# First full version of a two-layer hybrid-attention trunk (MLA, forgetting, block-sparse, differential and memory heads, then a convolution-gated FFN) with split float32r matmuls

A Trainium2 kernel in Tile, reviewed for correctness before it was run.

## The reference

~~~python
import math
import jax
import jax.numpy as jnp
from jax import lax
import numpy as np
D_MODEL = 1024
BATCH = 1
SEQ = 512
DEPTH = 2
MEM_LEN = 256
N_HEADS_GROUP = 4
HEAD_DIM = 64
GROUP_WIDTH = N_HEADS_GROUP * HEAD_DIM
N_GROUPS = 5
MIX_WIDTH = N_GROUPS * GROUP_WIDTH
MLA_Q_RANK = 192
MLA_KV_RANK = 128
MLA_NOPE_DIM = 64
MLA_ROPE_DIM = 32
MLA_QK_DIM = MLA_NOPE_DIM + MLA_ROPE_DIM
DIFF_QK_DIM = HEAD_DIM // 2
ROPE_THETA = 500000.0
ROT_MOBA = HEAD_DIM // 4
ROT_DIFF = DIFF_QK_DIM // 4
POS_OFFSET_MAX = 8192
MOBA_BLOCK = 256
MOBA_TOPK = 3
MOBA_Q_CHUNK = 64
Q_BLOCK = 128
D_FF = ((8 * D_MODEL // 3 + 127) // 128) * 128
CONV_WIDTH = 3
EPS = 1e-6
NEG_INF = -1e30
IN_SIZES = (MLA_Q_RANK, MLA_KV_RANK, MLA_ROPE_DIM,
            3 * GROUP_WIDTH, N_HEADS_GROUP,
            3 * GROUP_WIDTH,
            3 * GROUP_WIDTH,
            GROUP_WIDTH)
D_IN = sum(IN_SIZES)
kernel_name = "hybrid_parallel_heads_mla_fox_moba_diff"
def _rms_norm(x, g):
    xf = x.astype(jnp.float32)
    y = xf * lax.rsqrt(jnp.mean(xf * xf, axis=-1, keepdims=True) + EPS)
    return (y * g.astype(jnp.float32)).astype(x.dtype)
def _heads(t, n):
    b, s, w = t.shape
    return t.reshape(b, s, n, w // n).transpose(0, 2, 1, 3)
def _merge(t):
    b, h, s, d = t.shape
    return t.transpose(0, 2, 1, 3).reshape(b, s, h * d)
def _split_pairs(t):
    b, s, _ = t.shape
    return t.reshape(b, s, N_HEADS_GROUP, 2, DIFF_QK_DIM).transpose(3, 0, 2, 1, 4)
def _rope_tables(positions, rot):
    inv = ROPE_THETA ** (-jnp.arange(0, rot, 2, dtype=jnp.float32) / rot)
    ang = positions.astype(jnp.float32)[:, None, :, None] * inv
    return jnp.cos(ang), jnp.sin(ang)
def _rope(x, cos, sin):
    rot = 2 * cos.shape[-1]
    xr = x[..., :rot].astype(jnp.float32)
    x1, x2 = xr[..., :rot // 2], xr[..., rot // 2:]
    r = jnp.concatenate([x1 * cos - x2 * sin, x1 * sin + x2 * cos], axis=-1).astype(x.dtype)
    return jnp.concatenate([r, x[..., rot:]], axis=-1)
def _causal_mask(start, n_q, n_k):
    return jnp.arange(n_k)[None, :] <= (start + jnp.arange(n_q))[:, None]
def _sweep(block_fn, seq, block):
    out = lax.map(block_fn, jnp.arange(seq // block))
    nb, b, h, q, d = out.shape
    return out.transpose(1, 2, 0, 3, 4).reshape(b, h, nb * q, d)
def _dense_causal_attention(q, k, v, scale, log_decay=None):
    seq = q.shape[2]
    def block(i):
        start = i * Q_BLOCK
        qb = lax.dynamic_slice_in_dim(q, start, Q_BLOCK, axis=2)
        s = jnp.einsum('bhqd,bhkd->bhqk', qb, k).astype(jnp.float32) * scale
        if log_decay is not None:
            cq = lax.dynamic_slice_in_dim(log_decay, start, Q_BLOCK, axis=2)
            s = s + (cq[..., :, None] - log_decay[..., None, :])
        s = jnp.where(_causal_mask(start, Q_BLOCK, seq), s, NEG_INF)
        p = jax.nn.softmax(s, axis=-1).astype(v.dtype)
        return jnp.einsum('bhqk,bhkd->bhqd', p, v)
    return _sweep(block, seq, Q_BLOCK)
def _diff_causal_attention(q1, q2, k1, k2, v, lam, scale):
    seq = q1.shape[2]
    def block(i):
        start = i * Q_BLOCK
        mask = _causal_mask(start, Q_BLOCK, seq)
        def probs(q, k):
            qb = lax.dynamic_slice_in_dim(q, start, Q_BLOCK, axis=2)
            s = jnp.einsum('bhqd,bhkd->bhqk', qb, k).astype(jnp.float32) * scale
            return jax.nn.softmax(jnp.where(mask, s, NEG_INF), axis=-1)
        p = (probs(q1, k1) - lam * probs(q2, k2)).astype(v.dtype)
        return jnp.einsum('bhqk,bhkd->bhqd', p, v)
    return _sweep(block, seq, Q_BLOCK)
def _moba_attention(q, k, v, scale):
    b, h, seq, d = q.shape
    nb = -(-seq // MOBA_BLOCK)
    pad = nb * MOBA_BLOCK - seq
    kp = jnp.pad(k, ((0, 0), (0, 0), (0, pad), (0, 0)))
    vp = jnp.pad(v, ((0, 0), (0, 0), (0, pad), (0, 0)))
    kb = kp.reshape(b, h, nb, MOBA_BLOCK, d)
    vb = vp.reshape(b, h, nb, MOBA_BLOCK, d)
    k_mean = jnp.mean(kb, axis=3)
    gate = jnp.einsum('bhsd,bhnd->bhsn', q, k_mean).astype(jnp.float32)
    q_blk = jnp.arange(seq) // MOBA_BLOCK
    past = jnp.arange(nb)[None, :] < q_blk[:, None]
    gate = jnp.where(past, gate, NEG_INF)
    topk = min(MOBA_TOPK, nb)
    _, sel = lax.top_k(gate, topk)
    sel_ok = sel < q_blk[:, None]
    bi = jnp.arange(b)[:, None, None, None]
    hi = jnp.arange(h)[None, :, None, None]
    n_sel = topk * MOBA_BLOCK
    def chunk(i):
        start = i * MOBA_Q_CHUNK
        qc = lax.dynamic_slice_in_dim(q, start, MOBA_Q_CHUNK, axis=2)
        idx = lax.dynamic_slice_in_dim(sel, start, MOBA_Q_CHUNK, axis=2)
        ok = lax.dynamic_slice_in_dim(sel_ok, start, MOBA_Q_CHUNK, axis=2)
        kg = kb[bi, hi, idx]
        vg = vb[bi, hi, idx]
        s_past = jnp.einsum('bhqd,bhqnkd->bhqnk', qc, kg).astype(jnp.float32) * scale
        s_past = jnp.where(ok[..., None], s_past, NEG_INF).reshape(b, h, MOBA_Q_CHUNK, n_sel)
        own = (start // MOBA_BLOCK) * MOBA_BLOCK
        k_own = lax.dynamic_slice_in_dim(kp, own, MOBA_BLOCK, axis=2)
        v_own = lax.dynamic_slice_in_dim(vp, own, MOBA_BLOCK, axis=2)
        s_own = jnp.einsum('bhqd,bhkd->bhqk', qc, k_own).astype(jnp.float32) * scale
        causal = (own + jnp.arange(MOBA_BLOCK))[None, :] <= (start + jnp.arange(MOBA_Q_CHUNK))[:, None]
        s_own = jnp.where(causal, s_own, NEG_INF)
        p = jax.nn.softmax(jnp.concatenate([s_past, s_own], axis=-1), axis=-1).astype(v.dtype)
        p_past = p[..., :n_sel].reshape(b, h, MOBA_Q_CHUNK, topk, MOBA_BLOCK)
        return (jnp.einsum('bhqnk,bhqnkd->bhqd', p_past, vg)
                + jnp.einsum('bhqk,bhkd->bhqd', p[..., n_sel:], v_own))
    return _sweep(chunk, seq, MOBA_Q_CHUNK)
def _memory_attention(q, k, v, scale):
    s = jnp.einsum('bhqd,bhmd->bhqm', q, k).astype(jnp.float32) * scale
    p = jax.nn.softmax(s, axis=-1).astype(v.dtype)
    return jnp.einsum('bhqm,bhmd->bhqd', p, v)
def _causal_dwconv(h, w, bias):
    seq = h.shape[1]
    hp = jnp.pad(h, ((0, 0), (CONV_WIDTH - 1, 0), (0, 0)))
    y = bias
    for j in range(CONV_WIDTH):
        y = y + w[j] * hp[:, j:j + seq]
    return y
def setup_inputs(seed: int = 0) -> dict:
    key = jax.random.key(seed)
    ks = iter(jax.random.split(key, 40))
    L = DEPTH
    def nrm(shape, scale):
        return scale * jax.random.normal(next(ks), shape, jnp.float32)
    def gain(shape):
        return 1.0 + 0.05 * jax.random.normal(next(ks), shape, jnp.float32)
    x = nrm((BATCH, SEQ, D_MODEL), 1.0)
    mem = nrm((BATCH, MEM_LEN, D_MODEL), 1.0)
    offset = jax.random.randint(next(ks), (BATCH, 1), 0, POS_OFFSET_MAX, dtype=jnp.int32)
    positions = offset + jnp.arange(SEQ, dtype=jnp.int32)[None, :]
    return {
        "x": x,
        "mem": mem,
        "positions": positions,
        "attn_norm": gain((L, D_MODEL)),
        "ffn_norm": gain((L, D_MODEL)),
        "mem_norm": gain((L, D_MODEL)),
        "w_in": nrm((L, D_MODEL, D_IN), D_MODEL ** -0.5),
        "mla_cq_norm": gain((L, MLA_Q_RANK)),
        "mla_ckv_norm": gain((L, MLA_KV_RANK)),
        "mla_w_uq": nrm((L, MLA_Q_RANK, N_HEADS_GROUP * MLA_QK_DIM), MLA_Q_RANK ** -0.5),
        "mla_w_ukv": nrm((L, MLA_KV_RANK, N_HEADS_GROUP * (MLA_NOPE_DIM + HEAD_DIM)), MLA_KV_RANK ** -0.5),
        "mla_q_norm": gain((L, MLA_QK_DIM)),
        "mla_k_norm": gain((L, MLA_QK_DIM)),
        "fox_b_f": 3.0 + 0.5 * jax.random.normal(next(ks), (L, N_HEADS_GROUP), jnp.float32),
        "fox_q_norm": gain((L, HEAD_DIM)),
        "fox_k_norm": gain((L, HEAD_DIM)),
        "moba_q_norm": gain((L, HEAD_DIM)),
        "moba_k_norm": gain((L, HEAD_DIM)),
        "diff_lambda": nrm((L, 4, DIFF_QK_DIM), 0.1),
        "diff_q_norm": gain((L, DIFF_QK_DIM)),
        "diff_k_norm": gain((L, DIFF_QK_DIM)),
        "diff_sub_norm": gain((L, HEAD_DIM)),
        "mem_w_kv": nrm((L, D_MODEL, 2 * GROUP_WIDTH), D_MODEL ** -0.5),
        "mem_q_norm": gain((L, HEAD_DIM)),
        "mem_k_norm": gain((L, HEAD_DIM)),
        "w_o": nrm((L, MIX_WIDTH, D_MODEL), MIX_WIDTH ** -0.5),
        "ffn_w_gate": nrm((L, D_MODEL, D_FF), D_MODEL ** -0.5),
        "ffn_w_up": nrm((L, D_MODEL, D_FF), D_MODEL ** -0.5),
        "ffn_conv_w": nrm((L, CONV_WIDTH, D_FF), CONV_WIDTH ** -0.5),
        "ffn_conv_b": nrm((L, D_FF), 0.02),
        "ffn_w_down": nrm((L, D_FF, D_MODEL), D_FF ** -0.5),
    }
def reference(x, mem, positions, attn_norm, ffn_norm, mem_norm, w_in,
              mla_cq_norm, mla_ckv_norm, mla_w_uq, mla_w_ukv, mla_q_norm, mla_k_norm,
              fox_b_f, fox_q_norm, fox_k_norm,
              moba_q_norm, moba_k_norm,
              diff_lambda, diff_q_norm, diff_k_norm, diff_sub_norm,
              mem_w_kv, mem_q_norm, mem_k_norm,
              w_o, ffn_w_gate, ffn_w_up, ffn_conv_w, ffn_conv_b, ffn_w_down):
    bsz, seq, _ = x.shape
    R = MLA_ROPE_DIM
    cos_a, sin_a = _rope_tables(positions, MLA_ROPE_DIM)
    cos_c, sin_c = _rope_tables(positions, ROT_MOBA)
    cos_d, sin_d = _rope_tables(positions, ROT_DIFF)
    split_at = np.cumsum(IN_SIZES)[:-1].tolist()
    for l in range(DEPTH):
        xn = _rms_norm(x, attn_norm[l])
        h = xn @ w_in[l]
        cq, ckv, kr, fox_qkv, fox_f, moba_qkv, diff_qkv, mem_q = jnp.split(h, split_at, axis=-1)
        q_a = _heads(_rms_norm(cq, mla_cq_norm[l]) @ mla_w_uq[l], N_HEADS_GROUP)
        kv_a = _heads(_rms_norm(ckv, mla_ckv_norm[l]) @ mla_w_ukv[l], N_HEADS_GROUP)
        gq, gk = mla_q_norm[l], mla_k_norm[l]
        q_a = jnp.concatenate([_rope(_rms_norm(q_a[..., :R], gq[:R]), cos_a, sin_a),
                               _rms_norm(q_a[..., R:], gq[R:])], axis=-1)
        k_nope = _rms_norm(kv_a[..., :MLA_NOPE_DIM], gk[R:])
        k_rope = _rope(_rms_norm(kr[:, None], gk[:R]), cos_a, sin_a)
        k_a = jnp.concatenate([jnp.broadcast_to(k_rope, k_nope.shape[:-1] + (R,)), k_nope], axis=-1)
        o_a = _dense_causal_attention(q_a, k_a, kv_a[..., MLA_NOPE_DIM:], MLA_QK_DIM ** -0.5)
        q_b, k_b, v_b = [_heads(t, N_HEADS_GROUP) for t in jnp.split(fox_qkv, 3, axis=-1)]
        log_f = jax.nn.log_sigmoid(fox_f.astype(jnp.float32) + fox_b_f[l].astype(jnp.float32))
        decay = jnp.cumsum(log_f, axis=1).transpose(0, 2, 1)
        o_b = _dense_causal_attention(_rms_norm(q_b, fox_q_norm[l]), _rms_norm(k_b, fox_k_norm[l]),
                                      v_b, HEAD_DIM ** -0.5, decay)
        q_c, k_c, v_c = [_heads(t, N_HEADS_GROUP) for t in jnp.split(moba_qkv, 3, axis=-1)]
        q_c = _rope(_rms_norm(q_c, moba_q_norm[l]), cos_c, sin_c)
        k_c = _rope(_rms_norm(k_c, moba_k_norm[l]), cos_c, sin_c)
        o_c = _moba_attention(q_c, k_c, v_c, HEAD_DIM ** -0.5)
        dq, dk, dv = jnp.split(diff_qkv, 3, axis=-1)
        q_d = _rope(_rms_norm(_split_pairs(dq), diff_q_norm[l]), cos_d, sin_d)
        k_d = _rope(_rms_norm(_split_pairs(dk), diff_k_norm[l]), cos_d, sin_d)
        lam_vec = diff_lambda[l].astype(jnp.float32)
        lam_init = 0.8 - 0.6 * math.exp(-0.3 * l)
        lam = (jnp.exp(jnp.sum(lam_vec[0] * lam_vec[1]))
               - jnp.exp(jnp.sum(lam_vec[2] * lam_vec[3])) + lam_init)
        o_d = _diff_causal_attention(q_d[0], q_d[1], k_d[0], k_d[1], _heads(dv, N_HEADS_GROUP),
                                     lam, DIFF_QK_DIM ** -0.5)
        o_d = _rms_norm(o_d, diff_sub_norm[l]) * (1.0 - lam_init)
        q_e = _rms_norm(_heads(mem_q, N_HEADS_GROUP), mem_q_norm[l])
        mem_kv = _rms_norm(mem, mem_norm[l]) @ mem_w_kv[l]
        k_e, v_e = [_heads(t, N_HEADS_GROUP) for t in jnp.split(mem_kv, 2, axis=-1)]
        o_e = _memory_attention(q_e, _rms_norm(k_e, mem_k_norm[l]), v_e, HEAD_DIM ** -0.5)
        mixed = jnp.concatenate([_merge(o_a), _merge(o_b), _merge(o_c), _merge(o_d), _merge(o_e)], axis=-1)
        x = x + mixed @ w_o[l]
        xn = _rms_norm(x, ffn_norm[l])
        gate = _causal_dwconv(xn @ ffn_w_gate[l], ffn_conv_w[l], ffn_conv_b[l])
        x = x + (jax.nn.silu(gate) * (xn @ ffn_w_up[l])) @ ffn_w_down[l]
    return x
_drawn_inputs = setup_inputs
def setup_inputs(seed=0):
    import zlib
    import numpy as np
    out = dict(_drawn_inputs(seed))
    spreads = {}
    factors = {'mem_norm': 8.0,
     'mla_cq_norm': 8.0,
     'mla_ckv_norm': 6.832,
     'mla_q_norm': 8.0,
     'mla_k_norm': 8.0,
     'fox_q_norm': 7.371,
     'fox_k_norm': 7.363,
     'moba_q_norm': 8.0,
     'moba_k_norm': 8.0,
     'mem_q_norm': 8.0,
     'mem_k_norm': 8.0,
     'ffn_conv_b': 4.05}
    for name, (base, spread) in spreads.items():
        noise = np.random.default_rng([zlib.crc32(name.encode()), seed]).standard_normal(out[name].shape)
        drawn = base * np.exp(spread * noise) if base else spread * noise
        out[name] = jnp.asarray(drawn.astype(out[name].dtype))
    for name, factor in factors.items():
        out[name] = (out[name] * factor).astype(out[name].dtype)
    return out
~~~

## The kernel

A first version; none has passed the check yet.

The kernel runs both layers of the trunk on one core, with the residual stream, the normalised activations and the rotary tables held in SBUF. Most matmul operands that need near-fp32 accuracy are split into a rounded float32r high part and a float32r remainder, and in most of these matmuls three products accumulate in PSUM. Attention is done per pair of heads, with value tiles padded by a zero gap so that both heads share one output bank. The FFN runs in two halves of eleven feature blocks, and the down projection uses all eight PSUM banks so that the next normalisation can start one token block at a time.

~~~python
import math
from contextlib import ExitStack
import concourse.bass as bass
import concourse.tile as tile
from concourse import mybir
from concourse._compat import with_exitstack
F32 = mybir.dt.float32
F32R = mybir.dt.float32r
I32 = mybir.dt.int32
AF = mybir.ActivationFunctionType
OP = mybir.AluOpType
AX = mybir.AxisListType
L = 2
D = 1024
KD = D // 128
S = 512
NT = S // 128
M = 256
DFF = 2816
NF = DFF // 128
EPS = 1e-6
NEG = -1e30
BIG = 3.0e38
NPAIR = 2
HALF_F = NF // 2
BLK = 6
INV_FREQ = [1.0, 0.44036659598350525, 0.1939227432012558, 0.08539710193872452,
            0.03760603070259094, 0.016560440883040428, 0.007292664609849453,
            0.0032114461064338684, 0.0014142135623842478, 0.0006227724370546639,
            0.00027424818836152554, 0.00012076973507646471, 5.3182957344688475e-05,
            2.34199997066753e-05, 1.0313385246263351e-05, 4.541670477919979e-06]
SM = {}
_o = 0
for _n, _w in (("mla_q", 96), ("mla_k", 96), ("fox_q", 64), ("fox_k", 64), ("moba_q", 64),
               ("moba_k", 64), ("diff_q", 32), ("diff_k", 32), ("mem_q", 64), ("mem_k", 64),
               ("b_f", 4), ("lam", 128)):
    SM[_n] = (_o, _o + _w)
    _o += _w
SM_W = _o
@with_exitstack
def trunk(ctx: ExitStack, tc: tile.TileContext, x_in, mem, pos, norms, sm, cols, conv,
          win_mla, win_pair, win_mem, mkv, uq, ukv, w_o, gu, w_down, out):
    nc = tc.nc
    V, A, P, T = nc.vector, nc.scalar, nc.gpsimd, nc.tensor
    const = ctx.enter_context(tc.tile_pool(name="const", bufs=1))
    sb = ctx.enter_context(tc.tile_pool(name="sb", bufs=1))
    ps = ctx.enter_context(tc.tile_pool(name="ps", bufs=2, space=bass.MemoryType.PSUM))
    BUFS = {"ws": 2, "wh": 6, "wl": 6, "qk": 4, "pt": 4, "v": 2, "mx": 2, "e": 4, "R": 1,
            "hr": 3, "qn": 2, "sq": 2, "st": 6}
    def sbt(shape, tag, dtype=F32):
        return sb.tile(shape, dtype, name=tag + "_t", tag=tag, bufs=BUFS[tag])
    def bank(tag):
        return ps.tile([128, 512], F32, name=tag + "_p", tag=tag, bufs=2)
    def f32(ap):
        return ap.bitcast(F32)
    jp = sbt([128, 128], "sq", I32)
    P.iota(jp, pattern=[[1, 128]], base=0, channel_multiplier=-1)
    ident = const.tile([128, 128], F32, name="ident")
    V.tensor_scalar(ident, jp, 0.0, None, op0=OP.is_equal)
    mask = const.tile([128, 512], F32, name="mask")
    P.memset(mask[:, :384], 0.0)
    V.tensor_scalar(mask[:, 384:], jp, 0.0, NEG, op0=OP.is_gt, op1=OP.mult)
    upto = const.tile([128, 128], F32, name="upto")
    V.tensor_scalar(upto, jp, 0.0, None, op0=OP.is_ge)
    ones = const.tile([128, 128], F32, name="ones")
    P.memset(ones, 1.0)
    blk = const.tile([128, 128], F32R, name="blk")
    P.memset(f32(blk), 0.0)
    P.memset(f32(blk[0:64, 0:64]), 1.0)
    P.memset(f32(blk[64:128, 64:128]), 1.0)
    mhalf = const.tile([128, 16], F32, name="mhalf")
    P.memset(mhalf, -0.5)
    eps_t = const.tile([128, 1], F32, name="eps_t")
    P.memset(eps_t, EPS)
    x = const.tile([128, NT, D], F32, name="x")
    xh = const.tile([128, KD, S], F32R, name="xh")
    xl = const.tile([128, KD, S], F32R, name="xl")
    cc = const.tile([128, NT, 2, 16], F32, name="cc")
    ss = const.tile([128, NT, 2, 16], F32, name="ss")
    krope = const.tile([128, NT, 32], F32, name="krope")
    xr = x_in.rearrange("(t p) d -> t p d", p=128)
    for t in range(NT):
        nc.sync.dma_start(x[:, t, :], xr[t])
    pi32 = const.tile([128, NT], I32, name="pi32")
    nc.sync.dma_start(pi32, pos)
    pf = const.tile([128, NT], F32, name="pf")
    V.tensor_copy(pf, pi32)
    inv = sbt([128, 16], "st")
    for i, f in enumerate(INV_FREQ):
        P.memset(inv[:, i:i + 1], f)
    ang = sbt([128, NT, 16], "hr")
    for t in range(NT):
        V.tensor_scalar(ang[:, t, :], inv, pf[:, t:t + 1], None, op0=OP.mult)
    MAGIC = 12582912.0
    C1 = 6.28125
    C2 = 0.0019350051879882812
    C3 = 2.0 * math.pi - C1 - C2
    kk = sbt([128, NT, 16], "hr")
    V.tensor_scalar(kk, ang, 1.0 / (2.0 * math.pi), MAGIC, op0=OP.mult, op1=OP.add)
    V.tensor_scalar(kk, kk, MAGIC, None, op0=OP.subtract)
    for c in (C1, C2, C3):
        V.scalar_tensor_tensor(ang, kk, -c, ang, op0=OP.mult, op1=OP.add)
    V.tensor_scalar(ang, ang, 3.1415925, -3.1415925, op0=OP.min, op1=OP.max)
    A.activation(ss[:, :, 1, :], ang, AF.Sin)
    V.scalar_tensor_tensor(kk, ang, -1.0, ang, op0=OP.mult, op1=OP.max)
    V.tensor_scalar(kk, kk, -1.0, math.pi / 2.0, op0=OP.mult, op1=OP.add)
    A.activation(cc[:, :, 0, :], kk, AF.Sin)
    V.tensor_copy(cc[:, :, 1, :], cc[:, :, 0, :])
    V.tensor_scalar(ss[:, :, 0, :], ss[:, :, 1, :], -1.0, None, op0=OP.mult)
    def split_w(src, shape, scale=None, rows=128, eng=None):
        n = shape[0] * shape[1] if len(shape) == 2 else shape[0]
        stg = sbt([128, 768], "ws")
        wh = sbt([128, 768], "wh", F32R)
        wl = sbt([128, 768], "wl", F32R)
        dst = stg[:, :n]
        if len(shape) == 2:
            dst = dst.rearrange("p (a b) -> p a b", a=shape[0])
        nc.sync.dma_start(dst, src)
        A.activation(wh[:, :n], stg[:, :n], AF.Copy)
        (eng or P).tensor_tensor(out=wl[:, :n], in0=stg[:, :n], in1=f32(wh[:, :n]), op=OP.subtract)
        return wh, wl
    def passes(dst, terms, first, last):
        n = len(terms)
        for i, (lt, rh) in enumerate(terms):
            T.matmul(dst, lt, rh, start=first and i == 0, stop=last and i == n - 1)
    def rstd(ssum, n, specs):
        v = sbt([128, 16], "st")
        r = sbt([128, 16], "st")
        for a, b, d in specs:
            V.tensor_scalar(v[:, a:b], ssum[:, a:b], 1.0 / d, EPS, op0=OP.mult, op1=OP.add)
        P.tensor_tensor(r[:, :n], v[:, :n], mhalf[:, :n], op=OP.pow)
        return r
    def norm_tok(src, gain, dh, dl, c0):
        xg = sbt([128, D], "pt")
        sq = sbt([128, 16], "st")
        A.activation(xg, src, AF.Square, accum_out=sq[:, 0:1])
        r = rstd(sq, 1, [(0, 1, D)])
        V.scalar_tensor_tensor(xg, src, r[:, 0:1], gain, op0=OP.mult, op1=OP.mult)
        for hf in range(2):
            tp = bank("tp")
            for j in range(4):
                k = 4 * hf + j
                T.transpose(tp[:, j * 128:(j + 1) * 128], xg[:, k * 128:(k + 1) * 128], ident)
            tv = tp.rearrange("p (a b) -> p a b", a=4)
            h = dh[:, 4 * hf:4 * hf + 4, c0:c0 + 128]
            A.activation(h, tv, AF.Copy)
            V.tensor_tensor(out=dl[:, 4 * hf:4 * hf + 4, c0:c0 + 128], in0=tv, in1=f32(h),
                            op=OP.subtract)
    def load_gain(which, l):
        g = sbt([128, D], "pt")
        src = norms[which, l:l + 1, :]
        nc.sync.dma_start(g, src.to_broadcast([128, D]))
        return g
    def proj_mm(acc, n, ws, per, t0, sh, sl):
        for k in range(KD):
            wh, wl = ws[k // per]
            o = (k % per) * n
            lh, ll = sh[:, k, t0:t0 + 128], sl[:, k, t0:t0 + 128]
            passes(acc[:, :n], [(lh, wh[:, o:o + n]), (lh, wl[:, o:o + n]), (ll, wh[:, o:o + n])],
                   k == 0, k == KD - 1)
    def evac_hl(dh, dl, src, dl_engine=None):
        A.activation(dh, src, AF.Copy)
        V.tensor_tensor(out=dl, in0=src, in1=f32(dh), op=OP.subtract)
    def rope(q, t, g, step):
        f = 16 // step
        xv = q.rearrange("p g (a f) -> p g a f", a=2)
        c = cc[:, t:t + 1, :, ::step].to_broadcast([128, g, 2, f])
        s = ss[:, t:t + 1, :, ::step].to_broadcast([128, g, 2, f])
        t1 = sbt([128, g, 2, f], "sq")
        t2 = sbt([128, g, 2, f], "sq")
        V.tensor_tensor(out=t1, in0=xv, in1=c, op=OP.mult)
        V.tensor_tensor(out=t2, in0=xv[:, :, ::-1, :], in1=s, op=OP.mult)
        V.tensor_tensor(out=xv, in0=t1, in1=t2, op=OP.add)
    def zero_gap(vt, nj):
        P.memset(f32(vt[:, :, :, 64:128]), 0.0)
    def put_v(vt, src, j):
        s2 = src.rearrange("p (a b) -> p a b", a=2)
        h = vt[:, 0, j, :].rearrange("p (a b) -> p a b", b=64)[:, ::2, :]
        lo = vt[:, 1, j, :].rearrange("p (a b) -> p a b", b=64)[:, ::2, :]
        V.tensor_copy(h, s2)
        P.tensor_tensor(out=lo, in0=s2, in1=f32(h), op=OP.subtract)
    def soft(e, n, sbank, bias, scale, st, rc):
        V.tensor_tensor_reduce(out=e[:, :n], in0=sbank[:, :n], in1=bias, scale=-scale, scalar=BIG,
                               op0=OP.add, op1=OP.min, accum_out=st[:, 0:1])
        A.activation(e[:, :n], e[:, :n], AF.Exp, bias=st[:, 0:1], scale=-1.0,
                     accum_out=st[:, 1:2])
        V.reciprocal(rc, st[:, 1:2])
    def scale_rows(e, n, rc):
        P.tensor_scalar(e[:, :n], e[:, :n], rc, 1.0, op0=OP.mult, op1=OP.mult)
    def put_pt(e, nj, pth, ptl, o):
        tp = bank("tp")
        for j in range(nj):
            T.transpose(tp[:, j * 128:(j + 1) * 128], e[:, j * 128:(j + 1) * 128], ident)
        evac_hl(pth[:, o:o + nj * 128], ptl[:, o:o + nj * 128], tp[:, :nj * 128])
    def av_causal(ob, vt, a, pth, ptl, first, last):
        va = vt[:, :, :, 64 * a:64 * a + 128]
        for j in range(4):
            def mv(p):
                if j == 3:
                    return p[:, 1536:1664]
                return p[:, 384 * j:1536].rearrange("p (i c) -> p i c", c=384)[:, :, 128 * j:128 * j + 128]
            mh, ml = mv(pth), mv(ptl)
            passes(ob[:, 128 * j:512], [(va[:, 0, j, :], mh), (va[:, 1, j, :], mh), (va[:, 0, j, :], ml)],
                   first and j == 0, last and j == 3)
    def attn_causal(l, kind, p, qk, vt, mx, extra):
        scale = {"mla": 96 ** -0.5, "diff": 32 ** -0.5}.get(kind, 0.125)
        ob = bank("o")
        for a in range(2):
            hd = 2 * p + a
            pth = sbt([128, 1664], "pt", F32R)
            ptl = sbt([128, 1664], "pt", F32R)
            if kind == "fox":
                csb = extra
                R = sbt([128, 512], "R")
                tp = bank("tp")
                for t in range(NT):
                    T.transpose(tp[:, t * 128:(t + 1) * 128],
                                csb[:, 4 * t + hd:4 * t + hd + 1].to_broadcast([128, 128]), ident)
                A.activation(R, tp, AF.Copy, scale=-1.0)
            for i in range(NT):
                n = 128 * (i + 1)
                mk = mask[:, 384 - 128 * i:512]
                qc = slice(128 * i, 128 * i + 128)
                e = sbt([128, 512], "e")
                st = sbt([128, 16], "st")
                if kind == "diff":
                    tl = qk[a]
                    e2 = sbt([128, 512], "e")
                    for m, em in ((0, e), (1, e2)):
                        sb_ = bank("s")
                        T.matmul(sb_[:, :n], tl[:, 0, m, qc], tl[:, 1, m, 0:n], start=True, stop=True)
                        soft(em, n, sb_, mk, scale, st[:, 4 * m:4 * m + 2], st[:, 4 * m + 2:4 * m + 3])
                    scale_rows(e, n, st[:, 2:3])
                    V.tensor_tensor(out=st[:, 8:9], in0=st[:, 6:7], in1=extra, op=OP.mult)
                    V.scalar_tensor_tensor(e[:, :n], e2[:, :n], st[:, 8:9], e[:, :n], op0=OP.mult, op1=OP.add)
                else:
                    sb_ = bank("s")
                    if kind == "mla":
                        tl = qk[a]
                        r = slice(0, 96)
                    else:
                        tl = qk[0]
                        r = slice(64 * a, 64 * a + 64)
                    qh, ql = tl[r, 0, 0, qc], tl[r, 0, 1, qc]
                    kh, kl = tl[r, 1, 0, 0:n], tl[r, 1, 1, 0:n]
                    passes(sb_[:, :n], [(qh, kh), (qh, kl), (ql, kh)], True, True)
                    if kind == "fox":
                        P.tensor_scalar(e[:, :n], R[:, :n], 1.0, csb[:, 4 * i + hd:4 * i + hd + 1],
                                        op0=OP.mult, op1=OP.add)
                        P.tensor_tensor(e[:, n - 128:n], e[:, n - 128:n], mask[:, 384:], op=OP.add)
                        mk = e[:, :n]
                    soft(e, n, sb_, mk, scale, st[:, 0:2], st[:, 2:3])
                    scale_rows(e, n, st[:, 2:3])
                put_pt(e, i + 1, pth, ptl, 384 * i)
            av_causal(ob, vt, a, pth, ptl, a == 0, a == 1)
        if kind == "diff":
            return ob
        evac_hl(mx[:, p, 0, :], mx[:, p, 1, :], ob)
    def sub_norm(ob, sg, mx, p):
        sq = sbt([128, 512], "e")
        A.activation(sq, ob, AF.Square)
        hl = sbt([128, 2, 512], "pt", F32R)
        V.tensor_copy(hl[:, 0, :], sq)
        P.tensor_tensor(out=hl[:, 1, :], in0=sq, in1=f32(hl[:, 0, :]), op=OP.subtract)
        sm_ = bank("s")
        passes(sm_, [(blk, hl[:, 0, :]), (blk, hl[:, 1, :])], True, True)
        y = sbt([128, 512], "e")
        V.tensor_scalar(sq, sm_, 1.0 / 64, EPS, op0=OP.mult, op1=OP.add)
        A.activation(y, sq, AF.Ln)
        A.activation(y, y, AF.Exp, scale=-0.5)
        t = sbt([128, 512], "e")
        V.tensor_tensor(out=t, in0=y, in1=y, op=OP.mult)
        V.scalar_tensor_tensor(t, t, -0.5, sq, op0=OP.mult, op1=OP.mult)
        V.scalar_tensor_tensor(y, t, 1.5, y, op0=OP.add, op1=OP.mult)
        V.scalar_tensor_tensor(t, ob, sg, y, op0=OP.mult, op1=OP.mult)
        A.activation(mx[:, p, 0, :], t, AF.Copy)
        P.tensor_tensor(out=mx[:, p, 1, :], in0=t, in1=f32(mx[:, p, 0, :]), op=OP.subtract)
    def attn_mem(p, qt, kt, vt, mx):
        ob = bank("o")
        for a in range(2):
            pth = sbt([128, 4, 256], "pt", F32R)
            ptl = sbt([128, 4, 256], "pt", F32R)
            r = slice(64 * a, 64 * a + 64)
            for i in range(NT):
                qc = slice(128 * i, 128 * i + 128)
                sb_ = bank("s")
                qh, ql = qt[r, p, 0, qc], qt[r, p, 1, qc]
                kh, kl = kt[r, p, 0, :], kt[r, p, 1, :]
                passes(sb_[:, :M], [(qh, kh), (qh, kl), (ql, kh)], True, True)
                e = sbt([128, 512], "e")
                st = sbt([128, 16], "st")
                soft(e, M, sb_, mask[:, 0:M], 0.125, st[:, 0:2], st[:, 2:3])
                scale_rows(e, M, st[:, 2:3])
                put_pt(e, 2, pth[:, i, :], ptl[:, i, :], 0)
            for j in range(2):
                mh, ml = pth[:, :, 128 * j:128 * j + 128], ptl[:, :, 128 * j:128 * j + 128]
                vh = vt[:, 0, 2 * p + j, 64 * a:64 * a + 128]
                vl = vt[:, 1, 2 * p + j, 64 * a:64 * a + 128]
                passes(ob, [(vh, mh), (vl, mh), (vh, ml)], a == 0 and j == 0, a == 1 and j == 1)
        evac_hl(mx[:, p, 0, :], mx[:, p, 1, :], ob)
    def head_norm(hr, dst, groups, gains, d, step=None, t=None):
        sq = sbt([128, groups, d], "sq")
        P.tensor_tensor(out=sq, in0=hr, in1=hr, op=OP.mult)
        ssum = sbt([128, 16], "st")
        V.tensor_reduce(ssum[:, :groups], sq, axis=AX.X, op=OP.add)
        r = rstd(ssum, groups, [(0, groups, d)])
        for g in range(groups):
            V.scalar_tensor_tensor(dst[:, g, :], hr[:, g, :], r[:, g:g + 1], gains[g],
                                   op0=OP.mult, op1=OP.mult)
        if step:
            rope(dst[:, :, 0:32 // step], t, groups, step)
    def wo_stage(l, chunks, after=None):
        for hf in range(2):
            ws = [split_w(w_o[l, ch * 128:(ch + 1) * 128, 512 * hf:512 * hf + 512], [512])
                  for mx, c, ch in chunks]
            for t in range(NT):
                tc_ = slice(128 * t, 128 * t + 128)
                acc = bank("acc")
                for ci, (mx, c, ch) in enumerate(chunks):
                    wh, wl = ws[ci]
                    mh, ml = mx[:, c, 0, tc_], mx[:, c, 1, tc_]
                    passes(acc, [(mh, wh[:, :512]), (mh, wl[:, :512]), (ml, wh[:, :512])],
                           ci == 0, ci == len(chunks) - 1)
                xs = x[:, t, 512 * hf:512 * hf + 512]
                V.tensor_tensor(out=xs, in0=xs, in1=acc, op=OP.add)
                if after and hf == 1:
                    after(t)
    for l in range(L):
        lam_init = 0.8 - 0.6 * math.exp(-0.3 * l)
        smt = const.tile([128, SM_W], F32, name=f"smt{l}", tag="smt")
        nc.sync.dma_start(smt, sm[l:l + 1, :].to_broadcast([128, SM_W]))
        colt = const.tile([128, 4], F32, name=f"colt{l}", tag="colt")
        nc.sync.dma_start(colt, cols[l])
        convt = const.tile([128, NF, 4], F32, name=f"convt{l}", tag="convt")
        nc.sync.dma_start(convt, conv[l])
        def gv(n):
            a, b = SM[n]
            return smt[:, a:b]
        if l == 0:
            ga = load_gain(0, 0)
            for t in range(NT):
                norm_tok(x[:, t, :], ga, xh, xl, 128 * t)
        gm = load_gain(2, l)
        mxh = sbt([128, KD, M], "mx", F32R)
        mxl = sbt([128, KD, M], "mx", F32R)
        for m in range(2):
            mt = sbt([128, D], "pt")
            nc.sync.dma_start(mt, mem[m * 128:(m + 1) * 128, :])
            norm_tok(mt, gm, mxh, mxl, 128 * m)
        kt = sbt([128, 2, 2, M], "qk", F32R)
        vte = sbt([128, 2, 4, 192], "v", F32R)
        zero_gap(vte, 4)
        wk = [split_w(mkv[l, 0, :, 3 * i:min(3 * i + 3, 8), :], [min(3, 8 - 3 * i), 256]) for i in range(3)]
        for m in range(2):
            acc = bank("acc")
            proj_mm(acc, 256, wk, 3, 128 * m, mxh, mxl)
            hr = sbt([128, 4, 64], "hr")
            A.activation(hr, acc[:, :256].rearrange("p (a b) -> p a b", a=4), AF.Copy)
            kn = sbt([128, 4, 64], "qn")
            head_norm(hr, kn, 4, [gv("mem_k")] * 4, 64)
            tp = bank("tp")
            for p in range(2):
                T.transpose(tp[:, p * 128:(p + 1) * 128],
                            kn[:, 2 * p:2 * p + 2, :].rearrange("p a b -> p (a b)"), ident)
            evac_hl(kt[:, :, 0, 128 * m:128 * m + 128], kt[:, :, 1, 128 * m:128 * m + 128],
                    tp[:, :256].rearrange("p (a b) -> p a b", a=2))
        wv = [split_w(mkv[l, 1, :, 3 * i:min(3 * i + 3, 8), :], [min(3, 8 - 3 * i), 256]) for i in range(3)]
        for m in range(2):
            acc = bank("acc")
            proj_mm(acc, 256, wv, 3, 128 * m, mxh, mxl)
            hr = sbt([128, 256], "hr")
            A.activation(hr, acc[:, :256], AF.Copy)
            for p in range(2):
                put_v(vte, hr[:, 128 * p:128 * p + 128], 2 * p + m)
        wq = [split_w(win_mem[l, :, 3 * i:min(3 * i + 3, 8), :], [min(3, 8 - 3 * i), 256]) for i in range(3)]
        qt = sbt([128, 2, 2, S], "qk", F32R)
        for t in range(NT):
            acc = bank("acc")
            proj_mm(acc, 256, wq, 3, 128 * t, xh, xl)
            hr = sbt([128, 4, 64], "hr")
            A.activation(hr, acc[:, :256].rearrange("p (a b) -> p a b", a=4), AF.Copy)
            qn = sbt([128, 4, 64], "qn")
            head_norm(hr, qn, 4, [gv("mem_q")] * 4, 64)
            tp = bank("tp")
            for p in range(2):
                T.transpose(tp[:, p * 128:(p + 1) * 128],
                            qn[:, 2 * p:2 * p + 2, :].rearrange("p a b -> p (a b)"), ident)
            evac_hl(qt[:, :, 0, 128 * t:128 * t + 128], qt[:, :, 1, 128 * t:128 * t + 128],
                    tp[:, :256].rearrange("p (a b) -> p a b", a=2))
        wm = [split_w(win_mla[l, :, 2 * i:2 * i + 2, :], [2, 356]) for i in range(4)]
        mxe = sbt([128, 2, 2, S], "mx", F32R)
        attn_mem(0, qt, kt, vte, mxe)
        attn_mem(1, qt, kt, vte, mxe)
        lath = sbt([128, 3, S], "pt", F32R)
        latl = sbt([128, 3, S], "pt", F32R)
        fz = const.tile([128, 16], F32, name=f"fz{l}", tag="fz")
        for t in range(NT):
            acc = bank("acc")
            proj_mm(acc, 356, wm, 2, 128 * t, xh, xl)
            hr = sbt([128, 356], "hr")
            A.activation(hr, acc[:, :356], AF.Copy)
            sq = sbt([128, 352], "sq")
            P.tensor_tensor(out=sq, in0=hr[:, :352], in1=hr[:, :352], op=OP.mult)
            ssum = sbt([128, 16], "st")
            for j, (a, b) in enumerate(((0, 192), (192, 320), (320, 352))):
                V.tensor_reduce(ssum[:, j:j + 1], sq[:, a:b], axis=AX.X, op=OP.add)
            r = rstd(ssum, 3, [(0, 1, 192), (1, 2, 128), (2, 3, 32)])
            lat = sbt([128, 320], "qn")
            V.tensor_scalar(lat[:, :192], hr[:, :192], r[:, 0:1], None, op0=OP.mult)
            V.tensor_scalar(lat[:, 192:], hr[:, 192:320], r[:, 1:2], None, op0=OP.mult)
            V.scalar_tensor_tensor(krope[:, t, :], hr[:, 320:352], r[:, 2:3], gv("mla_k")[:, 0:32],
                                   op0=OP.mult, op1=OP.mult)
            rope(krope[:, t:t + 1, :], t, 1, 1)
            V.tensor_copy(fz[:, 4 * t:4 * t + 4], hr[:, 352:356])
            tp = bank("tp")
            T.transpose(tp[:, 0:128], lat[:, 0:128], ident)
            T.transpose(tp[:, 128:256], lat[:, 192:320], ident)
            T.transpose(tp[0:64, 256:384], lat[:, 128:192], ident)
            ts_ = slice(128 * t, 128 * t + 128)
            tv = tp[:, :256].rearrange("p (a b) -> p a b", a=2)
            evac_hl(lath[:, 0:2, ts_], latl[:, 0:2, ts_], tv)
            evac_hl(lath[0:64, 2, ts_], latl[0:64, 2, ts_], tp[0:64, 256:384])
        zt = const.tile([128, 16], F32, name=f"zt{l}", tag="zt")
        bf = gv("b_f")
        V.tensor_tensor(out=zt.rearrange("p (t h) -> p t h", t=4), in0=fz.rearrange("p (t h) -> p t h", t=4),
                        in1=bf[:, None, :].to_broadcast([128, 4, 4]), op=OP.add)
        mn = sbt([128, 16], "st")
        V.scalar_tensor_tensor(mn, zt, -1.0, zt, op0=OP.mult, op1=OP.min)
        ez = const.tile([128, 16], F32, name=f"ez{l}", tag="ez")
        A.activation(ez, mn, AF.Exp)
        u = sbt([128, 16], "st")
        V.tensor_scalar(u, ez, 1.0, None, op0=OP.add)
        lg = const.tile([128, 16], F32, name=f"lg{l}", tag="lg")
        A.activation(lg, u, AF.Ln)
        V.tensor_scalar(u, u, 1.0, None, op0=OP.subtract)
        iz = sbt([128, 16], "st")
        V.tensor_scalar(iz, u, 0.0, None, op0=OP.is_equal)
        V.tensor_tensor(out=u, in0=u, in1=iz, op=OP.add)
        V.reciprocal(u, u)
        V.tensor_tensor(out=lg, in0=lg, in1=ez, op=OP.mult)
        V.tensor_tensor(out=lg, in0=lg, in1=u, op=OP.mult)
        V.tensor_tensor(out=iz, in0=iz, in1=ez, op=OP.mult)
        V.tensor_tensor(out=lg, in0=lg, in1=iz, op=OP.add)
        V.scalar_tensor_tensor(lg, zt, 0.0, lg, op0=OP.min, op1=OP.subtract)
        V.tensor_scalar(lg, lg, 8.0, None, op0=OP.mult)
        cb = bank("s")
        for t in range(NT):
            for t2 in range(t + 1):
                T.matmul(cb[:, 4 * t:4 * t + 4], upto if t2 == t else ones, lg[:, 4 * t2:4 * t2 + 4],
                         start=t2 == 0, stop=t2 == t)
        csb = const.tile([128, 16], F32, name=f"csb{l}", tag="csb")
        V.tensor_copy(csb, cb[:, :16])
        lm = gv("lam")
        lp = sbt([128, 64], "sq")
        V.tensor_tensor(out=lp.rearrange("p (a b) -> p a b", a=2),
                        in0=lm.rearrange("p (a c b) -> p a c b", a=2, c=2)[:, :, 0, :],
                        in1=lm.rearrange("p (a c b) -> p a c b", a=2, c=2)[:, :, 1, :], op=OP.mult)
        ls = const.tile([128, 4], F32, name=f"ls{l}", tag="ls")
        V.tensor_reduce(ls[:, 0:2], lp.rearrange("p (a b) -> p a b", a=2), axis=AX.X, op=OP.add)
        A.activation(ls[:, 0:2], ls[:, 0:2], AF.Exp)
        V.tensor_tensor(out=ls[:, 2:3], in0=ls[:, 1:2], in1=ls[:, 0:1], op=OP.subtract)
        V.tensor_scalar(ls[:, 2:3], ls[:, 2:3], lam_init, None, op0=OP.subtract)
        V.tensor_scalar(ls[:, 3:4], colt[:, 3:4], 1.0 - lam_init, None, op0=OP.mult)
        stg = sbt([128, 768], "ws")
        nc.sync.dma_start(stg[:, 0:384], uq[l, 0:128, :])
        nc.sync.dma_start(stg[0:64, 384:768], uq[l, 128:192, :])
        uh = sbt([128, 768], "wh", F32R)
        ul = sbt([128, 768], "wl", F32R)
        for rr, a, b, c in ((slice(0, 128), 0, 384, 0), (slice(0, 64), 384, 768, 1)):
            A.activation(uh[rr, a:b], stg[rr, a:b], AF.Copy, scale=colt[rr, c:c + 1])
            V.scalar_tensor_tensor(ul[rr, a:b], stg[rr, a:b], colt[rr, c:c + 1], f32(uh[rr, a:b]),
                                   op0=OP.mult, op1=OP.subtract)
        stg = sbt([128, 768], "ws")
        nc.sync.dma_start(stg[:, 0:512], ukv[l])
        kvh = sbt([128, 768], "wh", F32R)
        kvl = sbt([128, 768], "wl", F32R)
        A.activation(kvh[:, 0:512], stg[:, 0:512], AF.Copy, scale=colt[:, 2:3])
        V.scalar_tensor_tensor(kvl[:, 0:512], stg[:, 0:512], colt[:, 2:3], f32(kvh[:, 0:512]),
                               op0=OP.mult, op1=OP.subtract)
        def up_proj(p):
            qk = [sbt([128, 2, 2, S], "qk", F32R) for _ in range(2)]
            vt = sbt([128, 2, 4, 192], "v", F32R)
            zero_gap(vt, 4)
            for t in range(NT):
                ts_ = slice(128 * t, 128 * t + 128)
                acc = bank("acc")
                q0, q1 = 192 * p, 384 + 192 * p
                h0, l0 = lath[:, 0, ts_], latl[:, 0, ts_]
                h2, l2 = lath[0:64, 2, ts_], latl[0:64, 2, ts_]
                passes(acc[:, :192], [(h0, uh[:, q0:q0 + 192]), (h0, ul[:, q0:q0 + 192]), (l0, uh[:, q0:q0 + 192]),
                                      (h2, uh[0:64, q1:q1 + 192]), (h2, ul[0:64, q1:q1 + 192]),
                                      (l2, uh[0:64, q1:q1 + 192])], True, True)
                hr = sbt([128, 448], "hr")
                A.activation(hr[:, 0:192], acc[:, :192], AF.Copy)
                acc = bank("acc")
                h1, l1 = lath[:, 1, ts_], latl[:, 1, ts_]
                k0 = 256 * p
                passes(acc[:, :256], [(h1, kvh[:, k0:k0 + 256]), (h1, kvl[:, k0:k0 + 256]),
                                      (l1, kvh[:, k0:k0 + 256])], True, True)
                A.activation(hr[:, 192:448], acc[:, :256], AF.Copy)
                sq = sbt([128, 320], "sq")
                P.tensor_tensor(out=sq, in0=hr[:, 0:320], in1=hr[:, 0:320], op=OP.mult)
                ssum = sbt([128, 16], "st")
                q3 = sq[:, 0:192].rearrange("p (a b) -> p a b", a=2)
                V.tensor_reduce(ssum[:, 0:2], q3[:, :, 0:32], axis=AX.X, op=OP.add)
                V.tensor_reduce(ssum[:, 2:4], q3[:, :, 32:96], axis=AX.X, op=OP.add)
                V.tensor_reduce(ssum[:, 4:6], sq[:, 192:320].rearrange("p (a b) -> p a b", a=2),
                                axis=AX.X, op=OP.add)
                r = rstd(ssum, 6, [(0, 2, 32), (2, 6, 64)])
                qn = sbt([128, 4, 96], "qn")
                gq, gk = gv("mla_q"), gv("mla_k")
                for a in range(2):
                    V.scalar_tensor_tensor(qn[:, a, 0:32], hr[:, 96 * a:96 * a + 32], r[:, a:a + 1],
                                           gq[:, 0:32], op0=OP.mult, op1=OP.mult)
                    V.scalar_tensor_tensor(qn[:, a, 32:96], hr[:, 96 * a + 32:96 * a + 96], r[:, 2 + a:3 + a],
                                           gq[:, 32:96], op0=OP.mult, op1=OP.mult)
                    V.scalar_tensor_tensor(qn[:, 2 + a, 32:96], hr[:, 192 + 64 * a:256 + 64 * a],
                                           r[:, 4 + a:5 + a], gk[:, 32:96], op0=OP.mult, op1=OP.mult)
                V.tensor_copy(qn[:, 2:4, 0:32], krope[:, t:t + 1, :].to_broadcast([128, 2, 32]))
                rope(qn[:, 0:2, 0:32], t, 2, 1)
                tp = bank("tp")
                for g in range(4):
                    T.transpose(tp[0:96, g * 128:(g + 1) * 128], qn[:, g, :], ident)
                tv = tp[0:96, :].rearrange("p (g c) -> p g c", g=4)
                for a in range(2):
                    src = tv[:, a::2, :]
                    evac_hl(qk[a][0:96, :, 0, ts_], qk[a][0:96, :, 1, ts_], src)
                put_v(vt, hr[:, 320:448], t)
            return qk, vt
        def load_pair(i):
            return [split_w(win_pair[l, i, :, 2 * j:2 * j + 2, :], [2, 384]) for j in range(4)]
        def proj_pair(kind, ws):
            vt = sbt([128, 2, 4, 192], "v", F32R)
            zero_gap(vt, 4)
            gq, gk = gv(kind + "_q"), gv(kind + "_k")
            qk = [sbt([128, 2, 2, S], "qk", F32R) for _ in range(2 if kind == "diff" else 1)]
            for t in range(NT):
                ts_ = slice(128 * t, 128 * t + 128)
                acc = bank("acc")
                proj_mm(acc, 384, ws, 2, 128 * t, xh, xl)
                hr = sbt([128, 384], "hr")
                A.activation(hr, acc[:, :384], AF.Copy)
                if kind != "diff":
                    qn = sbt([128, 4, 64], "qn")
                    head_norm(hr[:, 0:256].rearrange("p (a b) -> p a b", a=4), qn, 4, [gq, gq, gk, gk], 64,
                              2 if kind == "moba" else None, t)
                    tp = bank("tp")
                    for g in range(2):
                        T.transpose(tp[:, g * 128:(g + 1) * 128],
                                    qn[:, 2 * g:2 * g + 2, :].rearrange("p a b -> p (a b)"), ident)
                    evac_hl(qk[0][:, :, 0, ts_], qk[0][:, :, 1, ts_],
                            tp[:, :256].rearrange("p (a b) -> p a b", a=2))
                else:
                    qn = sbt([128, 8, 32], "qn")
                    head_norm(hr[:, 0:256].rearrange("p (a b) -> p a b", a=8), qn, 8, [gq] * 4 + [gk] * 4, 32,
                              4, t)
                    for w in range(2):
                        stk = sbt([128, 4, 4, 32], "e")
                        src = qn[:, 4 * w:4 * w + 4, None, :].to_broadcast([128, 4, 2, 32])
                        hs, ls_ = ((slice(0, 2), slice(2, 4)), (slice(0, 4, 2), slice(1, 4, 2)))[w]
                        V.tensor_copy(stk.bitcast(F32R)[:, :, hs, :], src)
                        V.tensor_tensor(out=stk[:, :, ls_, :], in0=src, in1=stk[:, :, hs, :], op=OP.subtract)
                        tp = bank("tp")
                        for g in range(4):
                            T.transpose(tp[:, g * 128:(g + 1) * 128],
                                        stk[:, g, :, :].rearrange("p a b -> p (a b)"), ident)
                        for a in range(2):
                            A.activation(qk[a][:, w, :, ts_],
                                         tp[:, 256 * a:256 * a + 256].rearrange("p (m c) -> p m c", m=2), AF.Copy)
                put_v(vt, hr[:, 256:384], t)
            return qk, vt
        mxa = sbt([128, 2, 2, S], "mx", F32R)
        wps = {0: load_pair(0)}
        cur = up_proj(0)
        attn_causal(l, "mla", 0, cur[0], cur[1], mxa, None)
        nxt = up_proj(1)
        wo_stage(l, [(mxe, 0, 8), (mxe, 1, 9)])
        attn_causal(l, "mla", 1, nxt[0], nxt[1], mxa, None)
        prev = [(mxa, 0, 0), (mxa, 1, 1)]
        for gi, kind in enumerate(("fox", "moba", "diff")):
            mx = sbt([128, 2, 2, S], "mx", F32R)
            for p in range(2):
                i = 2 * gi + p
                ws = wps.pop(i)
                qk, vt = proj_pair(kind, ws)
                if i + 1 < 6:
                    wps[i + 1] = load_pair(i + 1)
                if kind == "diff":
                    ob = attn_causal(l, kind, p, qk, vt, mx, ls[:, 2:3])
                    sub_norm(ob, ls[:, 3:4], mx, p)
                else:
                    attn_causal(l, kind, p, qk, vt, mx, csb if kind == "fox" else None)
                if p == 0:
                    wo_stage(l, prev)
            prev = [(mx, 0, 2 + 2 * gi), (mx, 1, 3 + 2 * gi)]
        gf = load_gain(1, l)
        wo_stage(l, prev, lambda t: norm_tok(x[:, t, :], gf, xh, xl, 128 * t))
        gtiles = {}
        def gu_block(f, g, k):
            b = f * 16 + g * 8 + k
            ti, bi = divmod(b, BLK)
            if ti not in gtiles:
                n = min(BLK, NF * 16 - BLK * ti) * 128
                gtiles[ti] = split_w(gu[l, ti, :, :n], [n], eng=V if ti % 3 else P)
            wh, wl = gtiles[ti]
            return wh[:, bi * 128:bi * 128 + 128], wl[:, bi * 128:bi * 128 + 128]
        for hf2 in range(2):
            G = []
            for i in range(4):
                g = sbt([128, 2, 2, S], "qk", F32R)
                G += [g[:, 0], g[:, 1]]
            for i in range(2):
                g = sbt([128, 2, 2, S], "mx", F32R)
                G += [g[:, 0], g[:, 1]]
            for fi in range(HALF_F):
                f = hf2 * HALF_F + fi
                bg = bank("acc" if f % 2 == 0 else "tp")
                bu = bank("s" if f % 2 == 0 else "o")
                for gsel, bk in ((0, bg), (1, bu)):
                    for k in range(KD):
                        wh, wl = gu_block(f, gsel, k)
                        passes(bk, [(wh, xh[:, k, :]), (wh, xl[:, k, :]), (wl, xh[:, k, :])],
                               k == 0, k == KD - 1)
                c = sbt([128, S], "e")
                A.activation(c, bg, AF.Identity, bias=convt[:, f, 3:4], scale=convt[:, f, 2:3])
                V.scalar_tensor_tensor(c[:, 1:], bg[:, :S - 1], convt[:, f, 1:2], c[:, 1:], op0=OP.mult, op1=OP.add)
                V.scalar_tensor_tensor(c[:, 2:], bg[:, :S - 2], convt[:, f, 0:1], c[:, 2:], op0=OP.mult, op1=OP.add)
                A.activation(c, c, AF.Silu)
                V.tensor_tensor(out=c, in0=c, in1=bu, op=OP.mult)
                A.activation(G[fi][:, 0, :], c, AF.Copy)
                P.tensor_tensor(out=G[fi][:, 1, :], in0=c, in1=f32(G[fi][:, 0, :]), op=OP.subtract)
            last = hf2 == 1
            if last and l + 1 < L:
                ga = load_gain(0, l + 1)
            tags = ["tp", "acc", "s", "o"]
            db = [[bank(tags[t]) for _ in range(2)] for t in range(NT)]
            LATE = 3
            def down_w(fi):
                f = hf2 * HALF_F + fi
                return [split_w(w_down[l, f * 128:(f + 1) * 128, 512 * h:512 * h + 512], [512],
                                eng=V if (f + h) % 2 else P) for h in range(2)]
            def down_mm(fi, t, w):
                ts_ = slice(128 * t, 128 * t + 128)
                gh, gl = G[fi][:, 0, ts_], G[fi][:, 1, ts_]
                for lt, which in ((gh, (0, 1)), (gl, (0,))):
                    for h in range(2):
                        for wi in which:
                            T.matmul(db[t][h], lt, w[h][wi][:, :512], start=fi == 0 and lt is gh and wi == 0,
                                     stop=fi == HALF_F - 1 and lt is gl)
            for fi in range(HALF_F - LATE):
                w = down_w(fi)
                for t in range(NT):
                    down_mm(fi, t, w)
            late = [down_w(fi) for fi in range(HALF_F - LATE, HALF_F)]
            for t in range(NT):
                for i, w in enumerate(late):
                    down_mm(HALF_F - LATE + i, t, w)
                for h in range(2):
                    xs = x[:, t, 512 * h:512 * h + 512]
                    V.tensor_tensor(out=xs, in0=xs, in1=db[t][h], op=OP.add)
                if last:
                    if l + 1 < L:
                        norm_tok(x[:, t, :], ga, xh, xl, 128 * t)
                    else:
                        nc.sync.dma_start(out[t * 128:(t + 1) * 128, :], x[:, t, :])
def layout(inp):
    import numpy as np
    c = np.ascontiguousarray
    g = {k: np.asarray(v) for k, v in inp.items()}
    a = {}
    a["x"] = c(g["x"][0])
    a["mem"] = c(g["mem"][0])
    a["pos"] = c(g["positions"][0].reshape(NT, 128).T)
    a["norms"] = c(np.stack([g["attn_norm"], g["ffn_norm"], g["mem_norm"]]))
    a["sm"] = c(np.concatenate([g["mla_q_norm"], g["mla_k_norm"], g["fox_q_norm"], g["fox_k_norm"],
                                g["moba_q_norm"], g["moba_k_norm"], g["diff_q_norm"], g["diff_k_norm"],
                                g["mem_q_norm"], g["mem_k_norm"], g["fox_b_f"],
                                g["diff_lambda"].reshape(L, 128)], axis=1))
    cols = np.zeros((L, 128, 4), np.float32)
    cols[:, :, 0] = g["mla_cq_norm"][:, 0:128]
    cols[:, 0:64, 1] = g["mla_cq_norm"][:, 128:192]
    cols[:, :, 2] = g["mla_ckv_norm"]
    cols[:, 0:64, 3] = g["diff_sub_norm"]
    cols[:, 64:128, 3] = g["diff_sub_norm"]
    a["cols"] = cols
    cv = np.concatenate([g["ffn_conv_w"], g["ffn_conv_b"][:, None, :]], axis=1)
    a["conv"] = c(cv.reshape(L, 4, NF, 128).transpose(0, 3, 2, 1))
    w = g["w_in"]
    def kp(m):
        return c(m.reshape(L, KD, 128, m.shape[2]).transpose(0, 2, 1, 3))
    a["win_mla"] = kp(np.concatenate([w[:, :, 0:352], w[:, :, 1120:1124]], axis=2))
    prs = []
    for base in (352, 1124, 1892):
        for p in range(2):
            o = base + 128 * p
            prs.append(kp(np.concatenate([w[:, :, o:o + 128], w[:, :, o + 256:o + 384], w[:, :, o + 512:o + 640]],
                                         axis=2)))
    a["win_pair"] = c(np.stack(prs, axis=1))
    a["win_mem"] = kp(w[:, :, 2660:2916])
    a["mkv"] = c(np.stack([kp(g["mem_w_kv"][:, :, 0:256]), kp(g["mem_w_kv"][:, :, 256:512])], axis=1))
    a["uq"] = c(g["mla_w_uq"])
    kv = g["mla_w_ukv"].reshape(L, 128, 2, 2, 2, 64)
    a["ukv"] = c(kv.transpose(0, 1, 2, 4, 3, 5).reshape(L, 128, 512))
    a["w_o"] = c(g["w_o"])
    nt = -(-NF * 16 // BLK)
    gu = np.stack([g["ffn_w_gate"], g["ffn_w_up"]], axis=1)
    gu = gu.reshape(L, 2, KD, 128, NF, 128).transpose(0, 4, 1, 2, 3, 5).reshape(L, NF * 16, 128, 128)
    pad = np.zeros((L, nt * BLK, 128, 128), np.float32)
    pad[:, :NF * 16] = gu
    a["gu"] = c(pad.reshape(L, nt, BLK, 128, 128).transpose(0, 1, 3, 2, 4).reshape(L, nt, 128, BLK * 128))
    a["w_down"] = c(g["ffn_w_down"])
    return a
_INS = ["x", "mem", "pos", "norms", "sm", "cols", "conv", "win_mla", "win_pair", "win_mem", "mkv", "uq", "ukv",
        "w_o", "gu", "w_down"]
def kernel(**inputs):
    import numpy as np
    import concourse.bacc as bacc
    from concourse.bass_utils import run_bass_kernel_spmd
    nc = bacc.Bacc("TRN2", target_bir_lowering=False, num_devices=1)
    a = layout(inputs)
    arrays, args = {}, []
    for n in _INS:
        arrays[f"in_{n}_dram"] = a[n]
        args.append(nc.dram_tensor(f"in_{n}_dram", a[n].shape, mybir.dt.from_np(a[n].dtype),
                                   kind="ExternalInput").ap())
    args.append(nc.dram_tensor("out_0_dram", (S, D), F32, kind="ExternalOutput").ap())
    with tile.TileContext(nc) as tc:
        trunk(tc, *args)
    r = run_bass_kernel_spmd(nc, [arrays], core_ids=[0])
    return r.results[0]["out_0_dram"].reshape(1, S, D)
~~~

## The check

The check is the build for the chip, then a run in the instruction-level simulator with its race detector on. The run must end, and the outputs must be finite and agree with the reference within bounds. The ways it can end:

A. it passes
B. a data race: two accesses to the same memory (SBUF, PSUM or DRAM) that nothing orders, a PSUM bank conflict among them
C. a semaphore race: a wait that different increments can meet, or an increment or clear that is not ordered with a wait and can change what the wait sees
D. deadlock or hang: instructions wait on each other for ever, whether the build finds the cycle, the simulator stops, or the run times out
E. NaN or inf turns up in an output or on the way
F. wrong values: finite, but they differ from the reference by more than the check allows
G. a read of memory that was never written or still holds another tile's data, or an access out of bounds
H. the build refuses the kernel: no space, an operand or instruction that the hardware rules do not allow, or a check of the builder such as low-precision accumulation
I. the chip stops the program with an error

## The review, before the run

**SBUF space.** With 32-byte padding the `sb` tags sum to 152,960 bytes per partition; the largest are `wh` and `wl` at 18,432 each, `qk` at 32,768 and `pt` at 26,624. `const` adds 58,784, for a total of 211,744. The Trainium skill's SBUF page gives about 208 KiB usable, or 212,992. It fits with about 1,200 bytes spare; 128-byte padding would overrun slightly.

**PSUM.** Four tags of two banks make eight. `db` takes all eight, and `tags[0]` is `"tp"`, so `norm_tok` for t=0 finds its banks drained. Every accumulating group outside `cb` has its bank to itself. The `cb` groups run one after another on disjoint columns, so a later `start` clears bits but not finished data.

**Slots, `wh`/`wl` (6 each).** `uh`, `kvh` and `load_pair(0)` make 6. A prefetched pair plus the two tiles of `wo_stage` also makes 6.

The doubtful place is the FFN. Block 176 starts f=11, and 176/6 is not whole, so `gtiles[29]` (blocks 174–179) stays live across the first down projection. `late` then wants 6 more tiles, 7 in all.
- `gtiles[29]` cannot be freed first, because f=11 needs a `tp` bank that `db[0]` holds until the last late weight arrives.
- The first late pair can be freed, because `down_mm(8, t)` for t=1..3 uses other banks and does not depend on the sixth tile.
- Ready matmuls may be moved ahead, so this costs time but closes no cycle.

**Other slots.**
- `pt`: `lath`, `latl` and one `pth`/`ptl` pair make 4. The second head waits only on `av_causal` of the first.
- `mx`: two live at every point, since `wo_stage(l, prev)` frees the old one before the next group.
- `qk`: two mla pairs make 4. `G` has 12 entries and 11 are used.
- `sq`: `rope` needs both slots, after the squares have been reduced.
- `e`: `sub_norm` needs 3 of 4.

**Unwritten reads.**
- `pth` block (i,j) lies at 384i+128j; `mv` reads only i ≥ j, with 1536:1664 as the special case.
- Rows 96–127 of mla `qk`, rows 64–127 of `lath[:, 2]` and the unwritten part of `uh` are never read.
- `zero_gap` fills columns 64:128 of every value tile.

**Engine rules.** No GpSimd operand is in PSUM: `put_v` and `split_w` read SBUF copies. No VectorE instruction takes two PSUM tensors. Two-input operations start in one quadrant. Every float32r output has 128 columns of M, and N never exceeds 512.

**Layouts.** Input slices 352, 1124, 1892 and 2660 match `IN_SIZES`. The `ukv` reorder gives both nope parts, then both values. The `w_o` chunks follow a, b, c, d, e. The FFN block index f·16+g·8+k matches `gu`.

**Numerics.**
- `soft` forms −scale·(s+mask), takes its minimum, then applies Exp with scale −1: a stable softmax. 1e30 stays finite.
- Fox decay is multiplied by 8 before the 0.125 scale.
- With two blocks, the MoBA selection equals dense causal attention.
- The diff stack yields all four hi/lo products, and `ls[:, 2:3]` is −λ.
- Range reduction leaves Sin within ±3.1415925.
- The log-sigmoid correction handles u = 1.

**Order.** Cross-engine order on declared tiles is generated. `xh` is rewritten only after its last reader in program order.

**Least trust.** Legality of some forms is not settled by the code: `OP.pow` on GpSimd, the reversed view `xv[:, :, ::-1, :]`, a 3-D moving operand against a 2-D output, and float32r operands partly filled by fp32 `memset` (`blk`, the gap). The constants 0 and 1 are exact, so only a producer-dtype check could object. After these come the thin SBUF margin and the seventh weight tile.

A 0.60, B 0.03, C 0.01, D 0.09, E 0.03, F 0.07, G 0.03, H 0.13, I 0.01
Forecast: A

## The result

The version passed the check.

## Why

The only evidence is one pass of the whole kernel, with no earlier try and no run with a part left out. The reasons below therefore come from the code, and every slip named is not run.

**The seventh weight tile.** `BUFS` gives `wh` and `wl` six slots each.
- In the first FFN half, f=0..10 uses blocks 0–175. Block 175 lies in tile 29 (174–179), and f=11 needs blocks 176–179 of that tile. `gtiles` outlives the half, so the tile stays held until the matmuls of f=11 on those four blocks have run, which in code order is after the down projection.
- `late` then loads six tiles into five slots, and the sixth (feature block 10, h=1) must wait. In code order its first reader, `down_mm(10, 0, ...)`, comes before `down_mm(8, t, ...)` for t=1..3, the last readers of the first late pair.
- Those later matmuls need only tiles already loaded, and they write other banks of `db`. Ready work may be moved ahead, so they can run, the first pair can be freed, and the sixth tile can take its slot.
- A second way out is open to the same reordering. `db[0][0]` takes only h=0 weights, so it can be finished and drained without the sixth tile; f=11 can then use its `tp` bank and free tile 29.
- If PE were pinned to the written order, the same counts would close a cycle. The pass shows only that no cycle was found; it does not show the schedule.

**Space.** By 32-byte padding the tiles take 211,744 bytes per partition of about 212,800. The build accepted them. One more `e` slot (2,048 bytes) would exceed that count.

**Two heads in one bank.** `zero_gap` clears columns 64:128 of each value tile, and `va = vt[:, :, :, 64 * a:64 * a + 128]` makes each head add zeros to the other's rows. Without the memset, the matmuls would read the gap of a value slot that was never written. The first matmul covers all 512 columns, `start` is set only by `first and j == 0` with a=0, and `stop` comes only at the end. A `start` for the second head would, by the Trainium skill's PSUM page, clear the written bits of the bank, and the first head's sums would be overwritten.

**Packed probabilities.** Block (i, j) is written at 384i+128j, and `mv` reads only i ≥ j. The case `p[:, 1536:1664]` covers j=3, which the 384-wide view cannot reach. The unwritten gaps are not read.

**PSUM in the down projection.** `db` takes all eight banks. `tags[0]` is `"tp"`, the tag that `norm_tok` needs, and the additions into `x` for t=0 release both of its banks before that `norm_tok`. `start=fi == 0 and lt is gh and wi == 0` holds once per bank.

**Numbers.** `soft` writes −scale·(s+bias), takes the minimum and feeds it as the bias of Exp with scale −1, so the exponent is at most about zero. `V.tensor_scalar(lg, lg, 8.0, None, op0=OP.mult)` cancels the later 0.125 on the decay. With two blocks of 256, every past block is selected, so dense causal attention equals the reference. `ls[:, 2:3]` holds −λ, and `scalar_tensor_tensor` adds it times the second map. The hi/lo products keep the main terms of each split matmul; the diff stack keeps all four.

**Accepted forms.** The pass shows that the build and simulator took `OP.pow` on GpSimd, the reversed view in `rope` and the fp32 `memset` into float32r tiles.

**Not settled.** The error margin, whether each precaution was needed, and where the build sets its true space limit are not shown.

## On a chip

The ScalarE page of the Trainium skill gives measured errors of up to 165 ULP for `exp` on silicon, so the accuracy of the softmax, SiLU and Ln/Exp steps on a chip is open. No chip run is shown, and nothing shown tells how closely the simulator follows the chip's float32r rounding or its GpSimd `pow`.

## The review in hindsight

The forecast was right. The deciding step was the count around `gtiles[29]`: seven weight tiles for six slots looks like a deadlock. The review did not stop at the count. It first ruled out the release of `gtiles[29]`, on the ground that `db[0]` holds the `tp` banks until the last late weight arrives. That was too strict: `db[0][0]` takes only h=0 weights, and the sixth tile is an h=1 weight. It then found a release that does hold: `down_mm(8, t)` for t=1..3 "uses other banks and does not depend on the sixth tile". That kept D at 0.09.

The space sum was also done with numbers and tested against a coarser padding, which would have overrun. The build's acceptance closed that doubt for the check.

The legality of `OP.pow`, the reversed view and the partly `memset` float32r tiles was left open and priced under H. The text of the kernel alone could not decide it, so the caution was fair. The order section is its thinnest part: it gives one sentence to cross-engine order and one to the rewrite of `xh`, and walks no other pair of accesses. No fault came of that here.

## What to carry to other kernels

When more tiles of a tag are live than it has slots, look for a holder whose last readers need neither the waiting tile nor anything behind it, and check that the scheduler may move those readers ahead. Look hardest where a weight tile straddles two stages because the block count does not divide evenly. When several heads accumulate into one PSUM bank through zero-padded operands, check that the padding columns are written and that only the first matmul of the shared group starts it.
